# A change to a kernel

A Trainium2 kernel in Tile. Each change is traced through the code before it is run; then its result is given, and at the end why.

## The inputs

From the reference program:

~~~python
D_MODEL = 1024
BATCH = 1
SEQ = 1024
DEPTH = 1
GRID_W = 64
CTX_LEN = 256
HEAD_DIM = 64
ROPE_THETA = 10000.0
NORM_EPS = 1e-6
F32 = jnp.float32
A_HEADS = 4
A_QK = HEAD_DIM
A_V = 2 * HEAD_DIM
A_QBLOCK = 128
B_HEADS = 4
B_DK = HEAD_DIM // 2
B_DV = HEAD_DIM
B_GATE_RANK = 16
B_GATE_TAU = 16.0
B_CHUNK = 64
C_HEADS = 4
C_DH = HEAD_DIM
NA_ROWS = 8
NA_COLS = 16
A_WIDTH = A_HEADS * A_V
B_WIDTH = B_HEADS * B_DV
C_WIDTH = C_HEADS * C_DH
MIX_WIDTH = A_WIDTH + B_WIDTH + C_WIDTH
IN_SIZES = (A_HEADS * 2 * A_QK, A_HEADS * 2 * A_QK, A_WIDTH,
            B_HEADS * B_DK, B_HEADS * B_DK, B_WIDTH, B_WIDTH, 2 * B_GATE_RANK,
            C_WIDTH, C_WIDTH, C_WIDTH)
IN_WIDTH = sum(IN_SIZES)
N_GROUPS = 4
EXPERTS_PER_GROUP = 8
N_EXPERTS = N_GROUPS * EXPERTS_PER_GROUP
TOP_K = 2
EXPERT_HIDDEN = 512
MOE_BLOCK = 128
kernel_name = 'hybrid_prefix_diffusion_trunk'
_drawn_inputs = setup_inputs
def setup_inputs(seed: int = 0) -> dict:
    key = jax.random.key(seed)
    ks = jax.random.split(key, 23)
    D = D_MODEL
    def nrm(k, shape, s):
        return jax.random.normal(k, shape, F32) * s
    return {
        'x': nrm(ks[0], (BATCH, SEQ, D), 1.0),
        'c': nrm(ks[1], (BATCH, D), 1.0),
        'ctx': nrm(ks[2], (BATCH, CTX_LEN, D), 1.0),
        'c_ctx': nrm(ks[3], (D,), 1.0),
        'w_mod': nrm(ks[4], (DEPTH, D, 6 * D), 0.5 * D ** -0.5),
        'b_mod': nrm(ks[5], (DEPTH, 6 * D), 0.02),
        'norm1_g': 1.0 + nrm(ks[6], (DEPTH, D), 0.02),
        'norm2_g': 1.0 + nrm(ks[7], (DEPTH, D), 0.02),
        'w_in': nrm(ks[8], (DEPTH, D, IN_WIDTH), D ** -0.5),
        'w_out': nrm(ks[9], (DEPTH, MIX_WIDTH, D), MIX_WIDTH ** -0.5),
        'diff_lambda': nrm(ks[10], (DEPTH, 4, A_QK), 0.1),
        'diff_sub_g': 1.0 + nrm(ks[11], (DEPTH, A_V), 0.02),
        'gla_w_decay': nrm(ks[12], (DEPTH, 2, B_GATE_RANK, B_HEADS * B_DK), B_GATE_RANK ** -0.5),
        'gla_b_decay': nrm(ks[13], (DEPTH, 2, B_HEADS * B_DK), 0.1),
        'gla_norm_g': 1.0 + nrm(ks[14], (DEPTH, B_DV), 0.02),
        'na_rel_bias': nrm(ks[15], (DEPTH, C_HEADS, 2 * NA_ROWS - 1, 2 * NA_COLS - 1), 0.02),
        'w_router_group': nrm(ks[16], (DEPTH, D, N_GROUPS), D ** -0.5),
        'b_router_group': nrm(ks[17], (DEPTH, N_GROUPS), 0.01),
        'w_router_expert': nrm(ks[18], (DEPTH, D, N_EXPERTS), D ** -0.5),
        'b_router_expert': nrm(ks[19], (DEPTH, N_EXPERTS), 0.01),
        'w_expert_up': nrm(ks[20], (DEPTH, N_EXPERTS, D, 2 * EXPERT_HIDDEN), D ** -0.5),
        'w_expert_down': nrm(ks[21], (DEPTH, N_EXPERTS, EXPERT_HIDDEN, D), EXPERT_HIDDEN ** -0.5),
        'final_g': 1.0 + nrm(ks[22], (D,), 0.02),
    }
def setup_inputs(seed=0):
    import zlib
    import numpy as np
    out = dict(_drawn_inputs(seed))
    spreads = {}
    factors = {'norm1_g': 8.0,
     'norm2_g': 4.216,
     'diff_lambda': 3.938,
     'diff_sub_g': 29.65,
     'gla_w_decay': 2.784,
     'gla_b_decay': 7.327,
     'gla_norm_g': 8.0,
     'na_rel_bias': 184.585,
     'b_router_group': 21.416,
     'b_router_expert': 21.74,
     'final_g': 24.428}
    for name, (base, spread) in spreads.items():
        noise = np.random.default_rng([zlib.crc32(name.encode()), seed]).standard_normal(out[name].shape)
        drawn = base * np.exp(spread * noise) if base else spread * noise
        out[name] = jnp.asarray(drawn.astype(out[name].dtype))
    for name, factor in factors.items():
        out[name] = (out[name] * factor).astype(out[name].dtype)
    return out
~~~

## The kernel

This version passes the check below. Parts that the changes do not touch are left out, as marked.

~~~python
import numpy as np
from contextlib import ExitStack
import concourse.bass as bass
import concourse.tile as tile
from concourse import mybir
from concourse.bass import ds
F32 = mybir.dt.float32
F32R = mybir.dt.float32r
I32 = mybir.dt.int32
U32 = mybir.dt.uint32
AF = mybir.ActivationFunctionType
OP = mybir.AluOpType
AX = mybir.AxisListType
PSUM = bass.MemoryType.PSUM
DRAM = bass.MemoryType.DRAM
D = 1024
T = 1024
L = 256
TL = T + L
NT = 8
NTL = 10
EPS = 1e-6
E = 32
# ... lines 24 to 26 left out
RW = 14
NOV = 16
TCH = [(0, 512), (512, 512), (1024, 256)]
NSLOT = (E + NOV) * CAP
def stage_names():
    return ["mod", "proj", "b", "c", "a", "out", "route", "moe"]
def body(nc, tc, d, tap=None, upto=None):
# ... lines 34 to 38 left out
    def dmab(t, src):
        nc.sync.dma_start(t, src)
    G = ctx.enter_context(tc.tile_pool(name="G", bufs=1))
    DR = ctx.enter_context(tc.tile_pool(name="DR", bufs=1, space=DRAM))
# ... lines 43 to 50 left out
    X1 = DR.tile([T, D], F32, name="X1")
# ... lines 52 to 55 left out
    def rsqrt_steps(v, r, t, eng):
        ri, vi = r.bitcast(I32), v.bitcast(I32)
        yield eng.tensor_scalar(ri, vi, -0.5, 1597463007.0, op0=OP.mult, op1=OP.add)
        for _ in range(3):
            yield eng.tensor_mul(t, r, r)
            if eng is nc.vector:
                yield eng.scalar_tensor_tensor(t, t, -0.5, v, op0=OP.mult, op1=OP.mult)
                yield eng.scalar_tensor_tensor(r, t, 1.5, r, op0=OP.add, op1=OP.mult)
            else:
                yield eng.tensor_mul(t, t, v)
                yield eng.tensor_scalar(t, t, -0.5, 1.5, op0=OP.mult, op1=OP.add)
                yield eng.tensor_mul(r, r, t)
    def run(g):
        for _ in g:
            pass
    def rsqrt(v, r, t, eng=nc.vector):
        run(rsqrt_steps(v, r, t, eng))
# ... lines 73 to 133 left out
    def mod_sums(i, a):
        for k in range(8):
# ... lines 136 to 140 left out
            else:
# ... lines 142 to 146 left out
                else:
                    pr = scratch[k // 2 % 2 if i == 0 else k % 4]
                    nc.scalar.activation(pr, w, AF.Copy, scale=c1)
                    o = scratch[2] if i == 0 else a[1]
                    nc.gpsimd.tensor_add(o, o, pr)
# ... lines 152 to 176 left out
    def x_scale(t0, sq):
# ... lines 178 to 182 left out
        yield from rsqrt_steps(v_, rt[:, 0, t0:t1], rt[:, 1, t0:t1], nc.vector)
# ... lines 184 to 186 left out
    pq = {x: pj1.tile([128, 512], F32, name="pj") for x in QKP}
# ... lines 188 to 211 left out
    run(mod_sums(0, sums))
    run(x_scale(0, [x_square(t) for t in range(4)]))
    wh0, wl0 = load_w(QB)
    load_x(4, NTL)
    run(x_scale(4, [x_square(t) for t in range(4, 8)]))
    run(x_scale(8, [x_square(t) for t in range(8, 10)]))
# ... lines 218 to 220 left out
    for n_, (k, ci) in enumerate(steps):
# ... lines 222 to 233 left out
        if r == 5 and i < 3:
            run(more)
# ... lines 236 to 250 left out
    PJ = ExitStack()
    pj = PJ.enter_context(tc.tile_pool(name="pj", bufs=3, space=PSUM))
# ... lines 253 to 258 left out
    def proj_t(wh, wl, c, t0, n):
        ps = pj.tile([128, 512], F32, name="pj")
# ... lines 261 to 269 left out
    def proj_k(wh, wl, t, n):
        ps = pj.tile([128, 512], F32, name="pj")
# ... lines 272 to 279 left out
    def job_rb(wh, wl):
        for t in range(NT):
            ps = yield from proj_k(wh, wl, t, 256)
# ... lines 283 to 294 left out
    def job_vg(wh, wl):
        for t in range(NTL):
            ps = yield from proj_k(wh, wl, t, 288)
# ... lines 298 to 300 left out
    def job_tok(dst, off):
        def f(wh, wl):
            for t in range(NTL):
                ps = yield from proj_k(wh, wl, t, 256)
# ... lines 305 to 309 left out
    def job_c(isq):
        def f(wh, wl):
            for c in range(2):
                for t0, n in TCH[:2 if isq else 3]:
                    ps = yield from proj_t(wh, wl, c * 128, t0, n)
# ... lines 315 to 329 left out
    def job_a(isq, p):
        def f(wh, wl):
            for t0, n in TCH[:2 if isq else 3]:
                pa = yield from proj_t(wh, wl, 0, t0, n)
                yield 1.3 * n / 512
                pb = yield from proj_t(wh, wl, 128, t0, n)
                if t0 < T:
                    C_, S_ = st["cos"][:, t0:t0 + n], st["sin"][:, t0:t0 + n]
                    rs = []
                    for x, y, op in ((pa, pb, OP.subtract), (pb, pa, OP.add)):
# ... lines 340 to 344 left out
                        rs.append(t1)
# ... lines 346 to 374 left out
    def chain():
# ... lines 376 to 378 left out
        w, job, before = nxt, job_rb, None
# ... lines 380 to 388 left out
        yield from last_steps()
# ... lines 390 to 400 left out
        live = set(range(len(gens)))
# ... lines 402 to 407 left out
    run(take(8 * 2.6))
    run(take(10 * 2.9))
# ... lines 410 to 412 left out
    mm = SM.enter_context(tc.tile_pool(name="mm", bufs=1))
    PB = ExitStack()
    pb = PB.enter_context(tc.tile_pool(name="pb", bufs=1, space=PSUM))
    def gen_m():
# ... lines 417 to 423 left out
        for q in range(8):
            a = [mm.tile([128, 512], F32, name=f"acc{z}", bufs=2 - z) for z in range(2)]
            for k in range(8):
# ... lines 427 to 437 left out
                else:
                    pr = mm.tile([128, 512], F32, name="pr")
                    nc.scalar.activation(pr, wm[:, 1], AF.Copy, scale=cact[:, k, 0:1])
                    nc.gpsimd.tensor_add(a[1], a[1], pr)
# ... lines 442 to 460 left out
    def gen_s():
# ... lines 462 to 498 left out
        dmab(grow, bass.AP(tensor=d["gla_g"].tensor, offset=d["gla_g"].offset, ap=[[0, 128], [0, 4], [1, 64]]))
# ... lines 500 to 509 left out
        for z in range(2):
# ... lines 511 to 516 left out
            tot.append(t_)
            dec.append(e_)
# ... lines 519 to 521 left out
        def part(n_):
            z, (c0, c1, seq) = flat[n_]
# ... lines 524 to 536 left out
        def update(z, c, kt):
            pk = pb.tile([128, 256], F32, name="po", bufs=1)
            for h in range(4):
                nc.tensor.matmul(pk[32 * h:32 * h + 32, 0:64], lhsT=kt[:, 32 * h:32 * h + 32],
                                 rhs=vb[:, c, 64 * h:64 * h + 64], start=True, stop=True, skip_group_check=True)
            if prev[z] is None:
                cur = bs.tile([128, 64], F32, name="s0")
                nc.vector.tensor_copy(cur, pk[:, 0:64])
            else:
                after = c + 1 if z == 0 else c - 1
                if c >= 8:
                    after = 0 if z == 0 else 7
                cur = S8[z][:, after, :]
                nc.vector.scalar_tensor_tensor(cur, prev[z], dec[z][:, c, :], pk[:, 0:64], op0=OP.mult, op1=OP.add)
            prev[z] = cur
# ... lines 552 to 554 left out
        for n_, (z, (c0, c1, seq)) in enumerate(flat):
            for i, c in enumerate(seq):
# ... lines 557 to 565 left out
                if wait:
                    update(*wait)
# ... lines 568 to 571 left out
        update(*wait)
# ... lines 573 to 575 left out
    def gen_l():
# ... lines 577 to 583 left out
        for i in range(2):
            q_ = bl.tile([128, 4, N], F32, name=f"qbd{i}", bufs=1)
            nc.gpsimd.memset(q_, 0.0)
            qbd.append(q_)
# ... lines 588 to 662 left out
        def queries(g):
            qx = []
            for z in range(2):
# ... lines 666 to 675 left out
                qx.append(eqf)
            return qx
        def out(g, qx):
            AT = state["AT"]
            oB = bl.tile([128, GT, 256], F32, name="oB")
            for c in range(GT):
                cg = g * GT + c
                sb = []
                for z in range(2):
# ... lines 685 to 687 left out
                    sb.append(s_.rearrange("p h v -> p (h v)"))
# ... lines 689 to 699 left out
        def readout(g):
# ... lines 701 to 707 left out
            for n_, _ in enumerate(rsqrt_steps(sB, rB[:, 0], rB[:, 1], nc.vector)):
# ... lines 709 to 725 left out
        def late(gens):
            for g_ in gens:
                yield from g_
# ... lines 729 to 731 left out
        for n_, (g, lv, hm) in enumerate(levels):
            nxt_ = prep(*levels[n_ + 1], n_ + 1) if n_ + 1 < len(levels) else None
            yield 1
            if hm == 32:
                run(tail)
# ... lines 737 to 748 left out
    def gen_c():
# ... lines 750 to 753 left out
        def load_heads(hp_):
            kk = c2.tile([128, 2, TL], F32R, name="ckk", bufs=1)
            master = c2.tile([128, 2, 513], F32, name="master", bufs=1)
            for j in range(2):
                h = 2 * hp_ + j
                dmab(kk[:, j, :].bitcast(F32), CK[:, h])
                pr = d["rpb"][h]
                dmab(master[:, j, :], bass.AP(tensor=pr.tensor, offset=pr.offset, ap=[[31, 8], [1, 16], [1, 513]]))
# ... lines 762 to 860 left out
    def wout_hi(k, hi, raw):
        nc.scalar.copy(hi[:, k, :], raw)
    late = {}
    def wout(row, t0):
        o1, x1 = late["o1"], late["x1"]
        hi = o1.tile([128, 2, D], F32R, name="whh", bufs=2)
        lo = o1.tile([128, 2, D], F32R, name="whl", bufs=2)
        for k in range(2):
            wout_load(row + 128 * k, x1[:, t0 + k, :], late["m2"], True)
            wout_part(k, hi, lo, x1[:, t0 + k, :])
        return hi, lo
    def gen_o(rows_of, hi, lo, last=False):
        o1, x1 = late["o1"], late["x1"]
        for t in range(NT):
            mix = rows_of(t)
            mh = o1.tile([128, 2, 128], F32R, name="mh", bufs=2)
            ml = o1.tile([128, 2, 128], F32R, name="ml", bufs=2)
            nc.scalar.copy(mh, mix)
            nc.vector.tensor_sub(ml, mix, mh.bitcast(F32))
            for n in range(2):
                cs = slice(512 * n, 512 * n + 512)
                ps = pj.tile([128, 512], F32, name="pj")
                for k in range(2):
                    nc.tensor.matmul(ps, lhsT=mh[:, k, :], rhs=hi[:, k, cs], start=(k == 0), stop=False)
                    nc.tensor.matmul(ps, lhsT=mh[:, k, :], rhs=lo[:, k, cs], start=False, stop=False)
# ... lines 886 to 892 stand in the diff
    Rp = ExitStack()
    A = ExitStack()
    O1 = ExitStack()
    qtl = {}
    def load_q(t, g):
        q = qtl[t, g] = late["aq"].tile([128, 2, 4, 128], F32R, name="aq")
        for z in range(2):
            src = QS[2 * z:2 * z + 2].rearrange("z i q t -> (z i) q t")[:, 4 * g:4 * g + 4, t * 128:(t + 1) * 128]
            for half in range(2):
                dmab(q[64 * half:64 * half + 64, z].bitcast(F32), src)
    def last_steps():
        ST.__exit__(None, None, None)
        HP.__exit__(None, None, None)
        late["xp"] = xp = Xp.__enter__()
        late["tabs"] = (xp.tile([128, 192], F32, name="iot"), xp.tile([128, 2, NT], F32, name="gate"),
                        xp.tile([128, NT, 9], F32, name="gmx"), xp.tile([128, 2, NT], F32, name="eid"),
                        xp.tile([128, 2, NT], F32, name="rk"), xp.tile([128, E], I32, name="sidx"),
                        xp.tile([128, E], I32, name="gidx"), xp.tile([128, NOV], I32, name="sido"),
                        xp.tile([128, NOV], I32, name="gido"), xp.tile([1, NOV], I32, name="bexp"),
                        xp.tile([1, 1], I32, name="novt"), xp.tile([128, NT, 36], F32, name="lg"),
                        xp.tile([128, E], F32, name="run"), xp.tile([128, E], F32, name="acc"),
                        xp.tile([128, 2], I32, name="g01"))
        aps = [A.enter_context(tc.tile_pool(name=f"ap{h}", bufs=1)) for h in range(4)]
        late["aq"] = A.enter_context(tc.tile_pool(name="aq", bufs=2))
        late["x1"] = x1 = O1.enter_context(tc.tile_pool(name="x1", bufs=1)).tile([128, NT, D], F32, name="x1")
        late["o1"] = o1 = O1.enter_context(tc.tile_pool(name="o1", bufs=1))
# ... lines 919 to 921 left out
        def load_x1(t0, t1):
            for t in range(t0, t1):
                dmab(x1[:, t, :], d["x"][t * 128:(t + 1) * 128, :])
# ... lines 925 to 937 left out
        yield from g
# ... lines 939 to 954 left out
    run(gen_o(lambda t: mixC[:, :, t * 128:(t + 1) * 128], *late["wC"], True))
# ... lines 956 to 964 left out
    V = nc.vector
    a2 = A.enter_context(tc.tile_pool(name="a2", bufs=2))
    pa1 = A.enter_context(tc.tile_pool(name="pa1", bufs=1, space=PSUM))
    pa2 = A.enter_context(tc.tile_pool(name="pa2", bufs=2, space=PSUM))
    O2 = ExitStack()
    rws.extend(Rp.enter_context(tc.tile_pool(name=f"rw{i}", bufs=1, side="right")) for i in range(RE))
    w1 = O2.enter_context(tc.tile_pool(name="w1", bufs=1, side="right"))
    w2 = O2.enter_context(tc.tile_pool(name="w2", bufs=2, side="right"))
    def apt():
        return pa2.tile([128, 512], F32, name="apt")
    lamv = w1.tile([128, 4, 64], F32, name="lamv")
    dl = d["dlam"]
    dmab(lamv, bass.AP(tensor=dl.tensor, offset=dl.offset, ap=[[0, 128], [64, 4], [1, 64]]))
# ... lines 978 to 989 left out
    m2b = w2.tile([128, D], F32, name="hT", bufs=1)
    dmab(m2b, mrow(0))
    wah = w1.tile([128, 4, D], F32R, name="wah")
    wal = w1.tile([128, 4, D], F32R, name="wal")
    m3r = w1.tile([128, D], F32, name="m3r")
    m4 = w1.tile([128, D], F32, name="m4")
    dmab(m3r, mrow(1))
    dmab(m4, mrow(2))
    g2 = w2.tile([128, D], F32, name="h2")
    dmab(g2, bcast_rows(d["norm2_g"], D))
    nc.gpsimd.tensor_scalar(m4, m4, 1.0, None, op0=OP.add)
    nc.gpsimd.tensor_mul(m4, m4, g2)
    wr = w1.tile([128, 8, 36], F32, name="wr")
    dmab(wr, d["wr"])
    br = w1.tile([128, 36], F32, name="br")
    dmab(br, bcast_rows(d["br"], 36))
    cid = w1.tile([128, 2, NT], F32, name="cid")
    dmab(cid, d["dest"])
    tri = w1.tile([128, 128], F32, name="tri")
    dmab(tri, d["tri"])
    one = w1.tile([128, 128], F32, name="one")
    nc.gpsimd.memset(one, 1.0)
    nc.gpsimd.memset(run_, 0.0)
    nc.gpsimd.memset(acc, 8192.0)
    mcol = w1.tile([128, 3, 8], F32, name="mcol")
    for i in range(2):
        dmab(mcol[:, i, :], bass.AP(tensor=mrf.tensor, offset=mrf.offset + (1 + i) * D, ap=[[1, 128], [128, 8]]))
# ... lines 1017 to 1023 stand in the diff
        for k in range(8):
            nc.tensor.matmul(pl[:, :36], lhsT=one, rhs=w3[:, k, :], start=(k == 0), stop=(k == 7))
        V.tensor_add(br, pl[:, :36], br)
    PIECES = [(0, 512), (512, 512), (1024, 256)]
# ... lines 1028 to 1036 stand in the diff
            self.h, self.t = h, t
            self.s, self.p, self.spare = [None, None], [None, None], [None, None]
    def a_scores(u, m):
        q = qtl[u.t, u.h // 2]
        i = 2 * (u.h % 2) + m
        k = kk[2 * u.h + m]
        S = St[m]
        u.s[m] = sv = S[:, :TL]
        u.spare[m] = S[:, TL:]
        for o, n in PIECES:
            nc.tensor.matmul(sv[:, o:o + n], lhsT=q[:, 0, i, :], rhs=k[:, o:o + n], start=True, stop=False)
            nc.tensor.matmul(sv[:, o:o + n], lhsT=q[:, 1, i, :], rhs=k[:, o:o + n], start=False, stop=True)
        V.tensor_reduce(u.nm[:, m:m + 1], sv, axis=AX.X, op=OP.max, negate=True)
    def a_exp(u, m):
        u.p[m] = p_ = a2.tile([128, TL], F32, name=f"p{m}")
        accu = tl[u.t].ss[:, 1, u.h:u.h + 1] if m == 0 else u.nm[:, 3:4]
        nc.scalar.activation(p_, u.s[m], AF.Exp, bias=u.nm[:, m:m + 1], accum_out=accu)
    def a_mix(u):
        nm, (p0, p1) = u.nm, u.p
        V.reciprocal(nm[:, 4:5], nm[:, 3:4])
        V.scalar_tensor_tensor(nm[:, 5:6], nm[:, 4:5], neglam, tl[u.t].ss[:, 1, u.h:u.h + 1], op0=OP.mult, op1=OP.mult)
        V.scalar_tensor_tensor(p0, p1, nm[:, 5:6], p0, op0=OP.mult, op1=OP.add)
    def a_trans(u, c0, nn):
        if c0 == 0:
            u.eT = a2.tile([128, TL], F32, name="eT")
        pt = apt()
        for i in range(nn):
            k = c0 + i
            nc.tensor.transpose(pt[:, i * 128:(i + 1) * 128], u.p[0][:, k * 128:(k + 1) * 128], ident)
        nc.scalar.copy(u.eT[:, c0 * 128:(c0 + nn) * 128], pt[:, :nn * 128])
    def a_values(u, po):
        u.po = po
        for k in range(NTL):
            nc.tensor.matmul(po[:, :128], lhsT=u.eT[:, k * 128:(k + 1) * 128], rhs=va[u.h][:, k, :],
                             start=(k == 0), stop=(k == NTL - 1))
    def a_out(u):
        T_ = tl[u.t]
        if u.h == 0:
            T_.oA = w2.tile([128, 4, 128], F32, name="oA")
        nc.scalar.copy(T_.oA[:, u.h, :], u.po[:, :128])
        jk = a2.tile([128, 128], F32, name="jk")
        nc.scalar.activation(jk, T_.oA[:, u.h, :], AF.Square, accum_out=T_.ss[:, 0, u.h:u.h + 1])
    class Til:
# ... lines 1080 to 1086 stand in the diff
            ss = self.ss[:, :, a:b]
            v = self.small("nv", [4])[:, :b - a]
            r = self.small("nr", [2, 4])[:, :, :b - a]
            W = self.eng
            if W is V:
                yield V.scalar_tensor_tensor(v, ss[:, 1], EPS, ss[:, 1], op0=OP.mult, op1=OP.mult)
                yield V.scalar_tensor_tensor(v, ss[:, 0], 1.0 / 128, v, op0=OP.mult, op1=OP.add)
            else:
                yield W.tensor_mul(v, ss[:, 1], ss[:, 1])
                yield W.tensor_scalar(v, v, EPS, None, op0=OP.mult)
                yield W.tensor_scalar(r[:, 1], ss[:, 0], 1.0 / 128, None, op0=OP.mult)
                yield W.tensor_add(v, v, r[:, 1])
            yield from rsqrt_steps(v, r[:, 0], r[:, 1], W)
            for h in range(a, b):
                yield W.tensor_scalar(self.oA[:, h, :], self.oA[:, h, :], r[:, 0, h - a:h - a + 1], None, op0=OP.mult)
        def mixt(self, a=0, b=4):
            if a == 0:
                self.x1 = w2.tile([128, D], F32, name="x1t", bufs=3)
                dmab(self.x1, X1[self.t * 128:(self.t + 1) * 128, :])
            pt = apt()
            for h in range(a, b):
                nc.tensor.transpose(pt[:, h * 128:(h + 1) * 128], self.oA[:, h, :], ident)
            if a == 0:
                self.m = w2.tile([128, 512], F32, name="mT", bufs=1)
                self.mh = w2.tile([128, 512], F32R, name="mh", bufs=1)
                self.ml = w2.tile([128, 512], F32R, name="ml", bufs=1)
# ... lines 1113 to 1115 left out
        def low(self, a=0, b=4, eng=nc.gpsimd):
            cs = slice(128 * a, 128 * b)
            eng.tensor_sub(self.ml[:, cs], self.m[:, cs], self.mh[:, cs].bitcast(F32))
# ... lines 1119 to 1125 left out
        def add_x1(self, ps):
            self.h2 = w2.tile([128, D], F32, name="h2")
            self.s2 = self.small("s2h", [2])
            for n in range(2):
                cs = slice(512 * n, 512 * n + 512)
                x = self.x1[:, cs]
                V.tensor_add(x, ps[:, cs], x)
                nc.scalar.activation(self.h2[:, cs], x, AF.Square, accum_out=self.s2[:, n:n + 1])
                self.ht(n)
        def proj(self, n, ps=None):
            ps = apt()[:, :256] if ps is None else ps
            cs = slice(256 * n, 256 * n + 256)
            for k in range(4):
                a, b = self.mh[:, 128 * k:128 * k + 128], self.ml[:, 128 * k:128 * k + 128]
                nc.tensor.matmul(ps, lhsT=a, rhs=wah[:, k, cs], start=(k == 0), stop=False)
                nc.tensor.matmul(ps, lhsT=a, rhs=wal[:, k, cs], start=False, stop=False)
                nc.tensor.matmul(ps, lhsT=b, rhs=wah[:, k, cs], start=False, stop=(k == 3))
            if self.t < NT - 2:
                ev = self.small("pev", [256])
                nc.scalar.copy(ev, ps)
                nc.gpsimd.tensor_add(self.x1[:, cs], ev, self.x1[:, cs])
            else:
                V.tensor_add(self.x1[:, cs], ps, self.x1[:, cs])
        def square(self):
            self.h2 = w2.tile([128, D], F32, name="h2")
            self.s2 = self.small("s2", [1])
            nc.scalar.activation(self.h2, self.x1, AF.Square, accum_out=self.s2)
        def norm2(self):
            last = self.t == NT - 1
            W = V if last else nc.gpsimd
            h2, s2 = self.h2, self.s2
            r2 = self.r2 = self.small("r2", [2])
            x = self.x1
            if last:
                yield W.tensor_scalar(s2[:, 0:1], s2[:, 0:1], s2[:, 1:2], 1.0 / D, op0=OP.add, op1=OP.mult)
# ... lines 1161 to 1167 stand in the diff
                yield W.tensor_add(h2, h2, m3r)
                nc.gpsimd.dma_start(H2[self.t * 128:(self.t + 1) * 128, :], h2)
                nc.gpsimd.dma_start(X1[self.t * 128:(self.t + 1) * 128, :], x)
        def late_h2(self):
            h2, x, r = self.h2, self.x1, self.r2[:, 0:1]
            rows = slice(self.t * 128, (self.t + 1) * 128)
            C = 640
            for a, b in ((0, 320), (320, C)):
                nc.scalar.activation(h2[:, a:b], x[:, a:b], AF.Copy, scale=r)
                nc.gpsimd.tensor_mul(h2[:, a:b], h2[:, a:b], m4[:, a:b])
                nc.gpsimd.tensor_add(h2[:, a:b], h2[:, a:b], m3r[:, a:b])
            V.scalar_tensor_tensor(h2[:, C:], x[:, C:], r, m4[:, C:], op0=OP.mult, op1=OP.mult)
            V.tensor_add(h2[:, C:], h2[:, C:], m3r[:, C:])
            nc.scalar.dma_start(H2[rows, :], h2)
            nc.scalar.dma_start(X1[rows, :], x)
        def ht(self, g, pt=None, eng=None):
            if g == 0:
                self.hT = (w2.tile([128, D], F32, name="hT", bufs=1) if self.t < NT - 2 else
                           a2.tile([128, TL], F32, name="p1")[:, :D]).rearrange("p (a b) -> p a b", a=8)
            pt = apt() if pt is None else pt
            for i in range(4):
                k = 4 * g + i
                nc.tensor.transpose(pt[:, i * 128:(i + 1) * 128], self.x1[:, k * 128:(k + 1) * 128], ident)
            hT = self.hT[:, 4 * g:4 * g + 4, :].rearrange("p a b -> p (a b)")
            if eng is None:
                nc.scalar.copy(hT, pt)
            else:
                eng.tensor_copy(hT, pt)
        def router_mm(self, pl):
            for k in range(8):
                nc.tensor.matmul(pl[:, :36], lhsT=self.hT[:, k, :], rhs=wr[:, k, :], start=(k == 0), stop=(k == 7))
        def router_add(self, pl):
            return V.scalar_tensor_tensor(lg[:, self.t, :], pl[:, :36], self.r2[:, 0:1], br, op0=OP.mult, op1=OP.add)
        def router(self, pl):
            self.router_mm(pl)
            self.router_add(pl)
        def ttr(self, out, a, b, op0, op1, init, acc_):
            return V.tensor_tensor_reduce(out=out, in0=a, in1=b, op0=op0, op1=op1, scale=1.0, scalar=init, accum_out=acc_)
        def choose(self):
            t = self.t
            l = lg[:, t, :]
            mx, gi = gmx[:, t, 0:1], self.small("gi", [1])
            f = self.small("fm", [3, E])
            yield V.tensor_reduce(mx, l[:, 0:4], axis=AX.X, op=OP.max)
            yield V.tensor_scalar(f[:, 0, :4], l[:, 0:4], mx, -99.0, op0=OP.is_equal, op1=OP.mult)
            yield self.ttr(f[:, 0, :4], f[:, 0, :4], cio[:, :4], OP.add, OP.min, 3.0e38, gi)
            lm = self.small("lm", [E])
            yield V.tensor_scalar(lm, cgrp, gi, 3.0e38, op0=OP.is_equal, op1=OP.mult)
            yield V.scalar_tensor_tensor(lm, lm, -3.0e38, l[:, 4:], op0=OP.add, op1=OP.add)
            m1, m2 = gmx[:, t, 1:2], gmx[:, t, 2:3]
            e1_, e2_ = eid[:, 0, t:t + 1], eid[:, 1, t:t + 1]
            yield V.max(gmx[:, t, 1:9], lm)
            yield V.tensor_scalar(f[:, 0], lm, m1, -99.0, op0=OP.is_equal, op1=OP.mult)
            yield V.tensor_scalar(f[:, 1], lm, m2, -99.0, op0=OP.is_equal, op1=OP.mult)
            yield self.ttr(f[:, 0], f[:, 0], cio[:, :E], OP.add, OP.min, 3.0e38, e1_)
            yield V.tensor_add(f[:, 1], f[:, 1], cio[:, :E])
            self.oh = [self.small(f"oh{j}", [E], 3) for j in range(2)]
            self.B = [self.small(f"tB{j}", [E], 3) for j in range(2)]
            yield V.tensor_scalar(f[:, 2], f[:, 1], e1_, 999.0, op0=OP.is_equal, op1=OP.mult)
            yield V.tensor_scalar(self.oh[0], cio99, e1_, None, op0=OP.is_equal)
            yield self.ttr(f[:, 2], f[:, 2], f[:, 1], OP.add, OP.min, 3.0e38, e2_)
            yield V.tensor_scalar(self.B[0], cio99, e1_, cid[:, 0, t:t + 1], op0=OP.is_equal, op1=OP.mult)
            yield V.tensor_scalar(self.oh[1], cio99, e2_, None, op0=OP.is_equal)
        def rank0(self, pw):
            self.pre = pw[:, 0:E]
            nc.tensor.matmul(self.pre, lhsT=one, rhs=run_, start=True, stop=False)
        def rank(self, pw=None):
            if pw is not None:
                self.rank0(pw)
            for j in range(2):
                nc.tensor.matmul(self.pre, lhsT=tri, rhs=self.oh[j], start=False, stop=(j == 1))
            for j in range(2):
                nc.gpsimd.tensor_add(run_, run_, self.oh[j])
        def place(self):
            r = [rk[:, j, self.t:self.t + 1] for j in range(2)]
            self.A = [self.small(f"tA{j}", [128]) for j in range(2)]
            for j in range(2):
                yield self.ttr(self.small("lm", [E]), self.oh[j], self.pre, OP.mult, OP.add, 0.0, r[j])
            yield V.tensor_scalar(self.B[1], cio99, eid[:, 1, self.t:self.t + 1], cid[:, 1, self.t:self.t + 1],
                                  op0=OP.is_equal, op1=OP.mult)
            for j in range(2):
                yield V.tensor_scalar(self.A[j], cio, r[j], None, op0=OP.is_equal)
        def table(self, pt, out=None):
            for j in range(2):
                nc.tensor.matmul(pt[:, :E], lhsT=self.A[j], rhs=self.B[j], start=(j == 0), stop=(j == 1))
            V.tensor_add(acc if out is None else out, pt[:, :E], acc)
    units = [Unit(t, h) for t in range(NT) for h in range(4)]
    tl = [Til(t) for t in range(NT)]
    NU = len(units)
    queue = []
    PA, PB = 8, 1
    def pump(n):
        while queue and n:
            try:
                next(queue[0])
                n -= 1
            except StopIteration:
                queue.pop(0)
    def finish(g):
        while g in queue:
            pump(1)
    LAGS = dict(norm=1, mixt=3, p0=4, p1=5, p2=6, p3=7, norm2=7, ht0=8, ht1=9, router=10, rank=12, table=14)
    plan = {}
# ... lines 1271 to 1281 stand in the diff
            plan.setdefault(4 * t + 4 + l_, {})[k_] = tl[t]
    ET = mybir.EngineType
    with tc.manual_schedule(engines={ET.PE, ET.DVE, ET.Activation}):
        t4, t5, t6, t7 = tl[4:]
        raws = {}
        for i in range(NU + 2):
            u = units[i] if i < NU else None
            u1 = units[i - 1] if 1 <= i <= NU else None
            u2 = units[i - 2] if i >= 2 else None
            todo = plan.get(i, {})
            if u:
                if u.h == 0:
                    tl[u.t].ss = w2.tile([128, 2, 4], F32, name="ss")
                if u.h % 2 == 0 and (u.t, u.h // 2) not in qtl:
                    load_q(u.t, u.h // 2)
                u.nm = a2.tile([128, 6], F32, name="nm", bufs=4)
            if u:
                a_scores(u, 0)
            if u2:
                a_trans(u2, 0, 4)
# ... lines 1302 to 1309 stand in the diff
            if u1:
                a_mix(u1)
            if u2:
                a_trans(u2, 8, 2)
            if u:
                a_exp(u, 0)
                a_exp(u, 1)
            if 1 <= i <= 4:
                wout_hi(i - 1, wah, raws[i - 1])
            if 2 <= i <= 5:
                wout_lo(i - 2, wah, wal, raws[i - 2])
            for n in range(4):
                if f"p{n}" in todo:
                    todo[f"p{n}"].proj(n)
            if i == NU + 1:
                run(t7.norm(0, 3))
                t6.proj(3, St[1][:, 512:768])
                t6.square()
                run(t6.norm2())
# ... lines 1329 to 1334 stand in the diff
                a_out(u2)
            if "mixt" in todo:
                todo["mixt"].mixt()
                todo["mixt"].low()
            if "ht0" in todo:
                todo["ht0"].ht(0)
            if "ht1" in todo:
                todo["ht1"].ht(1)
            if "rank" in todo:
                t_ = todo["rank"]
                finish(t_.g1)
                t_.rank(u.spare[1] if u else St[0][:, TL:])
                t_.g2 = t_.place()
                queue.append(t_.g2)
            if "router" in todo:
                t_ = todo["router"]
                t_.router(apt())
                t_.g1 = t_.choose()
                queue.append(t_.g1)
            if "table" in todo:
                finish(todo["table"].g2)
                todo["table"].table(apt())
            if "norm" in todo:
                run(todo["norm"].norm())
            if "norm2" in todo:
                todo["norm2"].square()
                run(todo["norm2"].norm2())
        def side(main, fill):
            for _ in main:
                next(fill, None)
        def seq(*gens):
            for g in gens:
                yield from g
        pr, pr2 = St[1][:, 0:512], St[0][:, 1024:1536]
        spare = [St[1][:, 512:1024], St[1][:, 1024:1536]]
        def ps_():
            spare.append(spare.pop(0))
            return spare[-1]
        def tables(*tls):
            for t_ in tls:
                t_.rank(ps_())
                yield
            for t_ in tls:
                yield from t_.place()
            for t_ in tls:
                t_.table(ps_())
                yield
        def later(f):
# ... lines 1383 to 1389 stand in the diff
            next(n3)
            next(rest, None)
        t7.low(0, 3, V)
        side(n3, rest)
        t7.proj_heads(St[0], 0, 0, 3)
        t7.mixt(3, 4)
        t7.low(3, 4, V)
# ... lines 1397 to 1414 stand in the diff
        t7.rank(ps_())
        run(t7.place())
        t7.table(ps_(), sidx)
        def slot_rows(s_, g_):
            V.tensor_scalar(g_, s_, 1024 * 8 + T - 1, None, op0=OP.bitwise_and)
        V.tensor_scalar(g01, sidx[:, 0:2], T - 1, None, op0=OP.bitwise_and)
        slot_rows(sidx, gidx)
        ptot = ps_()[:, :E]
        nc.tensor.matmul(ptot, lhsT=one, rhs=run_, start=True, stop=True)
        V.tensor_copy(run_, ptot)
    A.__exit__(None, None, None)
    if upto == "out":
        out_tap("lg", lg)
        out_tap("H2", H2)
    O2.__exit__(None, None, None)
    def overflow_tables():
        def bc(ap2, n):
            return ap2[:, :, None].to_broadcast([128, NT, n])
        def rt_(name, shape, dt=F32, bufs=1):
            return e1.tile([128] + shape, dt, name=name, bufs=bufs)
        ge = rt_("ge", [NT, 4])
        V.tensor_tensor(ge, lg[:, :, 0:4], bc(gmx[:, :, 0], 4), op=OP.subtract)
        yield
        nc.scalar.activation(ge, ge, AF.Exp)
        yield
        pg = rt_("pg", [NT])
        V.tensor_reduce(pg, ge, axis=AX.X, op=OP.add)
# ... lines 1442 to 1450 left out
        V.tensor_scalar(ds_, dd, 1.0, None, op0=OP.add)
# ... lines 1452 to 1460 left out
        ci32 = rt_("ci32", [E], I32)
        V.tensor_scalar(ci32, run_, 127.0, None, op0=OP.add)
        yield
        V.tensor_scalar(ci32, ci32, 7, None, op0=OP.arith_shift_right)
        yield
        ob = rt_("ob", [E])
# ... lines 1467 to 1470 left out
        oin = rt_("oin", [E])
        one_ = rt_("one_", [E])
        nc.gpsimd.memset(one_, 1.0)
        yield
        V.tensor_tensor_scan(oin, one_, ob, 0.0, op0=OP.mult, op1=OP.add)
        yield
        oex = rt_("oex", [E])
        V.tensor_sub(oex, oin, ob)
        yield
        V.tensor_copy(novt, oin[0:1, E - 1:E])
        yield
        be = e1.tile([1, NOV, E], F32, name="be")
        V.tensor_tensor(be, oin[0:1, None, :].to_broadcast([1, NOV, E]), cio[0:1, :NOV, None].to_broadcast([1, NOV, E]),
# ... lines 1484 to 1486 left out
        V.tensor_reduce(bs, be, axis=AX.X, op=OP.add)
        yield
        V.tensor_scalar(bs, bs, float(E - 1), None, op0=OP.min)
# ... lines 1490 to 1492 left out
        OH = rt_("OH", [NT, E])
        col = rt_("col", [2, NT])
        for j in range(2):
            V.tensor_tensor(OH, cio99[:, None, :].to_broadcast([128, NT, E]), bc(eid[:, j, :], E), op=OP.is_equal)
            yield
            V.tensor_tensor(OH, OH, oex[:, None, :].to_broadcast([128, NT, E]), op=OP.mult)
# ... lines 1499 to 1506 left out
        V.tensor_scalar(ri, ri, 7, None, op0=OP.arith_shift_right)
# ... lines 1508 to 1534 left out
        V.tensor_scalar(sido, ptf, 8192.0, None, op0=OP.add)
# ... lines 1536 to 1538 left out
    rws = [Ex.enter_context(tc.tile_pool(name=f"rw{i}", bufs=1)) for i in range(RE, RW)] + rws
# ... lines 1540 to 1547 left out
    def e_load(src, n):
        out = []
        for kk in range(n):
            if early:
                raw = early.pop(0)
# ... lines 1553 to 1592 left out
    def e_scatter(py, si_, last=False):
# ... lines 1594 to 1601 left out
    blocks = [x for e in range(E) for x in ((0, e), (1, e - 1)) if x[1] >= 0] + [(1, E - 1)]
    stream = [(b, k) for b, (kind, e) in enumerate(blocks) for k in range((8, 4)[kind])]
    loaded, pieces, xs, sgs, acts, scat = {}, {}, {}, {}, {}, []
    def load_block(b):
        kind, e = blocks[b]
        src = (d["w_up"], d["w_down"])[kind][e].rearrange("(k p) f -> p k f", p=128)
# ... lines 1608 to 1616 left out
    with tc.manual_schedule(engines={ET.PE, ET.DVE, ET.Activation}):
        extra = {}
        for b, (kind, e) in enumerate(blocks):
            j0 = stream.index((b, 0))
            if kind == 1:
                before = j0 - 4 if e < E - 1 else j0
                extra.setdefault(before, []).append(("h", e, 0))
            if kind == 0 and e:
                prev = max(i for i in range(b) if blocks[i][0] == 0)
                jn = stream.index((prev + 1, 0)) if prev + 1 < b else j0
                extra.setdefault(jn + (1 if jn < j0 else 0), []).append(("x", e, 0))
                extra.setdefault(jn + (2 if jn < j0 else 0), []).append(("x", e, 1))
# ... lines 1629 to 1638 left out
        for j, (b, k) in enumerate(stream):
            kind, e = blocks[b]
            for what, e_, g in extra.get(j, ()):
# ... lines 1642 to 1644 left out
                else:
# ... lines 1646 to 1648 left out
                    if g == 1 and e_ + 2 < E:
# ... lines 1650 to 1660 left out
            if kind == 1 and k == 3:
                i_ = e_scatter(ps, sU[:, e:e + 1], e == E - 1)
                for p_ in scat:
                    tc.declare_no_dep(i_.ins, p_.ins, reason="rows of other tokens or choices")
                scat.append(i_)
# ... lines 1666 to 1668 left out
    for t in range(0, NT, 2):
        x2 = ring()
        rws.pop()
        dmab(x2, X1.rearrange("(t p) f -> p t f", p=128)[:, t:t + 2, :])
        xts += [x2[:, 0, :], x2[:, 1, :]]
    fg = ring()[:, 0, :]
    rws.pop()
    dmab(fg, bcast_rows(d["final_g"], D))
    nov = nc.values_load(novt[0:1, 0:1], min_val=0, max_val=NOV)
    with tc.For_i(0, nov, 1) as i:
        ev = nc.values_load(bexp[0:1, ds(i, 1)], engines=[mybir.EngineType.SP], min_val=0, max_val=E - 1)
# ... lines 1680 to 1688 left out
        for k, w in enumerate(e_load(d["w_up"][ds(ev, 1)].rearrange("o (k p) f -> p (o k) f", p=128), 4)):
            e_mm(pu, k, 8, split(w), x)
        e_turn(e_silu(pu), 4, *act, 0)
        py = pd.tile([128, D], F32, name="epy")
# ... lines 1693 to 1699 left out
    for t in range(NT):
        yts.append(ring())
# ... lines 1702 to 1715 left out
    def f_rsqrt(a, b):
# ... lines 1717 to 1719 left out
        yield from rsqrt_steps(s_, r3[:, 0, a:b], r3[:, 1, a:b], nc.vector)
# ... lines 1721 to 1730 left out
    with tc.manual_schedule(engines={ET.DVE}):
        for g in (f_sum(0), f_sum(1), f_rsqrt(0, 2), f_out(0), f_sum(2), f_out(1), f_sum(3), f_rsqrt(2, 4), f_out(2), f_sum(4),
                  f_out(3), f_sum(5), f_rsqrt(4, 6), f_out(4), f_sum(6), f_out(5), f_rsqrt(6, 7), f_sum(7), f_out(6),
                  f_rsqrt(7, 8), f_out(7)):
            run(g)
# ... lines 1736 to 1742 left out
for _s in _SIZES:
    _OFF.append(_OFF[-1] + _s)
def _columns():
    o = dict(zip(("qa", "ka", "va", "qb", "kb", "vb", "rb", "gb", "qn", "kn", "vn"), _OFF))
# ... lines 1747 to 1759 left out
    for _, c in parts:
        offs.append(n)
# ... lines 1762 to 1764 left out
def _constants():
# ... lines 1766 to 1775 left out
    for hm in (1, 2, 4, 8, 16):
        r = p[:, None] % 32
        masks.append((r // (2 * hm) == q[None] // (2 * hm)) & (r // hm != q[None] // hm))
# ... lines 1779 to 1792 left out
    c["iota"] = np.tile(np.concatenate([io, io[:E] - 99, io[:E] // 8 - 99]), (128, 1)).astype(f4)
# ... lines 1794 to 1796 left out
def prepare(x, c, ctx, c_ctx, w_mod, b_mod, norm1_g, norm2_g, w_in, w_out, diff_lambda, diff_sub_g, gla_w_decay,
# ... lines 1798 to 1801 left out
    o = dict(_constants())
# ... lines 1803 to 1828 left out
    o["w_up"] = con(a["w_expert_up"][0])
    o["w_down"] = con(a["w_expert_down"][0])
    return o
def kernel(**inputs):
    import concourse.bacc as bacc
    from concourse.bass_utils import run_bass_kernel_spmd
# ... lines 1835 to 1844 left out
~~~

## The check

Each version is built for the chip and then run in the instruction-level simulator with its race detector on. The run must end, and the outputs must be finite and agree with the reference within bounds. A version can fail by a data race, a semaphore race, a deadlock, NaN or inf, wrong values, a read of memory that it has not written, or a refusal by the build. The simulator fills memory that was never written with NaN and refuses most reads of bytes that still belong to an earlier tile. Tile gives a tile its slot at its first write; tiles of one tag take their slots in the order in which the code first writes them, while other ready work may be reordered; a deadlock over slots is found when the kernel is built.

## Change 1, to the kernel above

~~~diff
--- before.py
+++ after.py
@@ -886,7 +886,7 @@
                     nc.tensor.matmul(ps, lhsT=ml[:, k, :], rhs=hi[:, k, cs], start=False, stop=(k == 1))
                 nc.vector.tensor_add(x1[:, t, cs], ps, x1[:, t, cs])
                 if last and n:
-                    dmab(X1[t * 128:(t + 1) * 128, :], x1[:, t, :])
+                    nc.gpsimd.dma_start(X1[t * 128:(t + 1) * 128, :], x1[:, t, :])
                 yield 1.3
     Xp = tc.tile_pool(name="Xp", bufs=1)
     RE, rws, early = 2, [], []
@@ -1017,7 +1017,7 @@
     dmab(mcol[:, 2, :], d["g2T"])
     nc.gpsimd.tensor_scalar(mcol[:, 1, :], mcol[:, 1, :], 1.0, None, op0=OP.add)
     nc.gpsimd.tensor_mul(mcol[:, 1, :], mcol[:, 1, :], mcol[:, 2, :])
-    w3 = w2.tile([128, D], F32, name="h2")[:, :288].rearrange("p (a b) -> p a b", a=8)
+    w3 = w2.tile([128, D], F32, name="x1t", bufs=3)[:, :288].rearrange("p (a b) -> p a b", a=8)
     nc.gpsimd.tensor_mul(w3, wr, mcol[:, 0, :, None].to_broadcast([128, 8, 36]))
     nc.gpsimd.tensor_mul(wr, wr, mcol[:, 1, :, None].to_broadcast([128, 8, 36]))
     def router_bias(pl):
@@ -1028,9 +1028,6 @@
     def ring():
         rws.append(rws.pop(0))
         return rws[-1].tile([128, 2, D], F32, name="wraw")
-    for i in range(RE):
-        early.append(rws[i].tile([128, 2, D], F32, name="wraw"))
-        dmab(early[i], d["w_up"][0].rearrange("(k p) f -> p k f", p=128)[:, 2 * i:2 * i + 2, :])
     St = [pa1.tile([128, 1536], F32, name=f"S{m}") for m in range(2)]
     class Unit:
         def __init__(self, t, h):
@@ -1080,7 +1077,7 @@
         def __init__(self, t):
             self.t = t
             self.ss = None
-            self.eng = nc.gpsimd if t < NT - 1 else V
+            self.eng = nc.gpsimd if t < NT - 4 else V
         def small(self, name, shape, bufs=2):
             return w2.tile([128] + shape, F32, name=name, bufs=bufs)
         def norm(self, a=0, b=4):
@@ -1161,7 +1158,7 @@
                 yield W.tensor_scalar(s2[:, 0:1], s2[:, 0:1], EPS, None, op0=OP.add)
             else:
                 yield W.tensor_scalar(s2, s2, 1.0 / D, EPS, op0=OP.mult, op1=OP.add)
-            yield from rsqrt_steps(s2[:, 0:1], r2[:, 0:1], r2[:, 1:2], W)
+            yield from rsqrt_steps(s2[:, 0:1], r2[:, 0:1], r2[:, 1:2], V if self.t > NT - 4 else W)
             if not last:
                 yield W.tensor_scalar(h2, x, r2[:, 0:1], None, op0=OP.mult)
                 yield W.tensor_mul(h2, h2, m4)
@@ -1271,11 +1268,11 @@
     for t in range(NT):
         lags = dict(LAGS)
         if t == NT - 4:
-            lags.update(table=99)
+            lags = dict(norm=1, mixt=2, p0=3, p1=4, p2=5, p3=6, norm2=6, ht0=7, ht1=8, router=9, rank=11, table=12)
         if t == NT - 3:
-            lags.update(ht0=8, ht1=8, router=99, rank=99, table=99)
+            lags = dict(norm=1, mixt=2, p0=3, p1=4, p2=5, p3=5, norm2=5, ht0=6, ht1=6, router=7)
         if t == NT - 2:
-            lags = dict(norm=1, mixt=3, p0=4, p1=4)
+            lags = dict(norm=1, mixt=2, p0=3)
         if t == NT - 1:
             lags = {}
         for k_, l_ in lags.items():
@@ -1302,8 +1299,11 @@
                 a_trans(u2, 4, 4)
             if u:
                 a_scores(u, 1)
-            if i == 1:
+            if i == 3:
                 router_bias(u.spare[1])
+            if 8 <= i < 8 + RE:
+                early.append(rws[i - 8].tile([128, 2, D], F32, name="wraw"))
+                dmab(early[-1], d["w_up"][0].rearrange("(k p) f -> p k f", p=128)[:, 2 * i - 16:2 * i - 14, :])
             if i < 4:
                 raws[i] = w2.tile([128, D], F32, name="h2")
                 wout_load(128 * i, raws[i], m2b)
@@ -1329,6 +1329,7 @@
             if u2:
                 a_values(u2, apt())
             if i == NU:
+                t6.proj(1)
                 t6.proj(2)
             pump(PA + PB)
             if u2:
@@ -1383,7 +1384,8 @@
             f()
             yield
         t7.mixt(0, 3)
-        t5.router_mm(pr)
+        t6.ht(0)
+        t6.ht(1)
         rest = seq(*queue)
         n3 = t7.norm(3, 4)
         for _ in range(5):
@@ -1397,18 +1399,18 @@
         t7.proj_heads(St[0], 1, 0, 3)
         t7.proj_heads(St[0], 0, 3, 4)
         t7.proj_heads(St[0], 1, 3, 4)
-        t6.ht(0)
-        t6.ht(1)
-        fill = seq(rest, later(lambda: t5.router_add(pr)), t5.choose(), later(lambda: t4.table(ps_())))
+        t6.router_mm(pr2)
+        t5.rank(ps_())
+        fill = seq(rest, t5.place(), later(lambda: t6.router_add(pr2)), t6.choose())
         for _ in range(12):
             next(fill, None)
         t7.add_x1(St[0])
-        t6.router_mm(pr2)
-        fill = seq(fill, later(lambda: t6.router_add(pr2)), t6.choose())
         side(t7.norm2(), fill)
         t7.router_mm(pr)
         t7.router_add(pr)
-        fill = seq(fill, tables(t5, t6))
+        run(fill)
+        t6.rank(ps_())
+        fill = seq(later(lambda: t5.table(ps_())), t6.place(), later(lambda: t6.table(ps_())))
         side(t7.choose(), fill)
         t7.late_h2()
         run(fill)
~~~

### Trace

1. The hunks, in order.
   - `gen_o`: the last X1 store moves from the sync queue to `nc.gpsimd.dma_start`.
   - `w3`: leaves tag `h2` (2 slots) for tag `x1t` (3 slots).
   - The two early `w_up[0]` loads leave the setup. They return inside the loop at `8 <= i < 8 + RE`.
   - `Til.eng`: V now serves t = 4..7, before only t = 7.
   - `norm2`: the rsqrt runs on V for t = 5, 6, 7.
   - Lags: t = 4, 5, 6 get new dicts, which move `mixt`, the projections, `ht`, `router`, `rank` and `table`.
   - `router_bias` moves from i = 1 to i = 3 and writes `u.spare[1]` (St[1], columns 1280 on).
   - `t6.proj(1)` is added at i = NU.
   - Tail: t5's router goes, and t6's transposes, router and choose, t5's rank and place, and the tables are reordered.

2. X1 store. Source and destination are both F32, so no cast is involved, and the Trainium skill lets a GpSimd-issued DMA do a plain copy. The later reader is `dmab(self.x1, X1[...])` on another queue. Two queues have no order of their own, but X1 is a tile of pool `DR`, so the tracked dependency puts a semaphore between them. That wait closes the question.

3. Does `w3` in `x1t` disturb the slots? First writes of that tag are now w3, t0 (i = 7), t1 (i = 11), t2 (i = 15). Tile t2 needs w3's slot, and w3's last reader is `router_bias` at i = 3, so it is free. Tag `h2` now starts g2, raws[0], raws[1], and so on. g2 was read by the GpSimd multiply into m4 before the loop, and raws[2] waits for `wout_lo(0)` at i = 2. That needs raws[0], `wah` and `wal`, none of which depends on raws[2].

4. `router_bias` at i = 3 issues after `a_scores(u, 1)`. Its `start=True` clears the written-bits of the third bank of St[1], but the score groups there have already had their `stop=True`, and clearing touches bits, not data. The first reader of the updated `br` is t0's router at i = 4 + 10 = 14.

5. Early loads. i = 8 gives `rws[0]` and slice 0:2; i = 9 gives `rws[1]` and slice 2:4. These are the same tiles and slices as before with RE = 2. `early` is filled long before `e_load` pops it, so the indices hold.

6. V for norm, t = 4..6. The `if W is V` branch uses `scalar_tensor_tensor` on [128, 4] SBUF tiles, and `rsqrt_steps` has a V branch too. All operands are in SBUF, legal on VectorE.

7. The plan, with i = 4t + 4 + lag.
   - t3 (default): norm 17, mixt 19, p0 20, p1 21, p2 22, p3 23, norm2 23, ht0 24, ht1 25, router 26, rank 28, table 30.
   - t4: norm 21, mixt 22, p0 23, p1 24, p2 25, p3 26, norm2 26, ht0 27, ht1 28, router 29, rank 31, table 32.
   - t5: norm 25, mixt 26, p0 27, p1 28, p2 29, p3 29, norm2 29, ht 30, router 31.
   - t6: norm 29, mixt 30, p0 31.

   Does one key at one i get overwritten by two tiles? No pair coincides, so no stage is dropped.

8. Do the single-slot tiles survive the shift? `mixt` makes `mT`, `mh` and `ml`, each `bufs=1`. `proj(n)` reads `self.mh` and `self.ml` for every n, so t's slots are released only after t's `proj(3)`.
   - t0 to t1: t0 p3 is at 11 and t1 mixt at 11. In one trip the `p{n}` loop stands above `mixt`, so release precedes reuse.
   - t4 to t5: p3 at 26, mixt at 26, the same order, fine.
   - t5 to t6: p3 at 29, mixt at 30, fine.
   - t3 to t4: t3 p3 is at 23 but t4 mixt is at 22. The reuse stands one trip before the last read. Formerly t4's mixt was at 23, just below the p3 call.

9. Is t3 to t4 only a delay? t4's `low()` at i = 22 makes the first write of its `ml`: `eng.tensor_sub(self.ml[:, cs], ...)` on GpSimd. That write waits for release of t3's `ml`, whose last reader is t3's `proj(3)` at i = 23. GpSimd could wait harmlessly if PE reached that `proj(3)` unaided.

10. PE at i = 23. The loop `for n in range(4): if f"p{n}" in todo: todo[f"p{n}"].proj(n)` takes n = 0 first: plan[23]["p0"] is t4. It takes n = 3 last: plan[23]["p3"] is t3. So t4's `proj(0)`, with `lhsT=b` from t4's `ml`, precedes t3's `proj(3)` on PE. The block is `manual_schedule` with `ET.PE`, so PE keeps code order.

11. The cycle: t4.proj(0) waits for t4's `ml`. That write waits for the one slot held by t3's `ml`. The slot waits for t3.proj(3), which stands behind t4.proj(0) on PE. No timing breaks it. `mh` has the same cycle; its writing line is left out, but `ml` alone is enough. Could a second slot exist? `name="ml", bufs=1` rules it out.

12. Remaining places, briefly. t6's projections: p0 at 31, p1 and p2 at i = 32, p3 at i = 33, each once. t5's `rank` in the tail needs `self.oh`. t5's choose enters the queue at i = 31 behind t4's place (5 steps); two pumps of 9 give it 13 of its 15 steps, and five `next(rest, None)` calls follow, so `oh` exists and is filled. t5's `self.pre` comes from a `ps_()` region. The following `ps_()` goes to t6 only after `run(fill)` has issued t5's place, so the ranks are read first.

13. Weighing. Every other change closes. The riskiest-looking ones, the `w3` tag and the DMA queue move, are held by slot order and tracked dependencies. The slot cycle at i = 22/23 is present on every schedule and involves only printed lines. Such a slot deadlock is expected to surface when the kernel is built, before any value is computed.

Verdict before the run: it deadlocks (chance of passing: 4 in 100).

### Result

The version deadlocked.

~~~text
DeadlockException: Deadlock detected!
Tile wraw_10179 (needed by I-10180, InstDMACopy from kernel.py::40) is waiting for a slot of tag 'wraw' (without tag= or offset=, a tile's tag is its name) of pool 'rw0' (bufs=1); all of that tag's slots are held by wraw_6962.
Tile wraw_10181 (needed by I-10182, InstDMACopy from kernel.py::40) is waiting for a slot of tag 'wraw' (without tag= or offset=, a tile's tag is its name) of pool 'rw1' (bufs=1); all of that tag's slots are held by wraw_7033.
Tile x1t_9213 (needed by I-9214, InstDMACopy from kernel.py::40) is waiting for a slot of tag 'x1t' (without tag= or offset=, a tile's tag is its name) of pool 'w2' (bufs=3); all of that tag's slots are held by x1t_8035, x1t_8345, x1t_8766.
Tile mh_8353 (needed by I-8356, InstTensorCopy from kernel.py::1112) is waiting for a slot of tag 'mh' (without tag= or offset=, a tile's tag is its name) of pool 'w2' (bufs=1); all of that tag's slots are held by mh_8043.
Tile apt_8403 (needed by I-8404, InstMatmult from kernel.py::1062) is waiting for a slot of tag 'apt' (without tag= or offset=, a tile's tag is its name) of pool 'pa2' (bufs=2); all of that tag's slots are held by apt_8381, apt_8387.
Tile aq_8905 (needed by I-8906, InstDMACopy from kernel.py::40) is waiting for a slot of tag 'aq' (without tag= or offset=, a tile's tag is its name) of pool 'aq' (bufs=2); all of that tag's slots are held by aq_8493, aq_8691.
If the tiles on a line above must be live at the same time, raise bufs= for their tag or give some of them another tag.
  line 1843, in kernel: with tile.TileContext(nc) as tc:
~~~

## Trying a fix

Steps 8 to 11 found it: `mh_8353`, wanted at kernel line 1112, is tile 4's, and holder `mh_8043` is tile 3's. The repair puts tile 4's `mixt` in trip 23, below tile 3's `p3`, yet finishes tile 4's `p3` by trip 26 for tile 5's `mixt`.

~~~diff
--- before.py
+++ after.py
@@ -1269,5 +1269,5 @@
         lags = dict(LAGS)
         if t == NT - 4:
-            lags = dict(norm=1, mixt=2, p0=3, p1=4, p2=5, p3=6, norm2=6, ht0=7, ht1=8, router=9, rank=11, table=12)
+            lags = dict(norm=1, mixt=3, p0=4, p1=5, p2=6, p3=6, norm2=6, ht0=7, ht1=8, router=9, rank=11, table=12)
         if t == NT - 3:
             lags = dict(norm=1, mixt=2, p0=3, p1=4, p2=5, p3=5, norm2=5, ht0=6, ht1=6, router=7)
~~~

Tile 4 now has `mixt` 23, `p0` 24, `p1` 25, `p2` and `p3` 26. Each single-slot handover has its last projection above the next `mixt`, and no plan key collides. The new risk is two projections in trip 26 through two `apt` and two `pev` slots; tile 5 has that shape in trip 29. A fault in the reordered tail, hidden until now, weighs more, though its ranks, places and tables recount cleanly. Chance of passing: 86 in 100.

The patched version passed the check.

The run confirms that one lag line is enough: tile 4's `mixt` returns to trip 23 and the other hunks of the change stay. It does not show them correct on a chip, where the patched version was not run. The patch cures the fault. It gives up the earlier `mixt` and first projections of tile 4 and puts its `p2` and `p3` together in trip 26. The message does not number its tiles, but `mixt` makes an `x1t` and then an `mh`, and the ids pair `x1t_8345` with `mh_8353` and, one tile earlier, `x1t_8035` with `mh_8043`. Line 1112, which writes `mh`, is left out.

## Why change 1 failed

The deciding rule comes from the code and the stated slot rule: on an engine held to written order, a one-slot tile's last read must not stand behind work that waits, directly or through other engines, for the next tile's first write. Before change 1, t4's mixt lag of 3 put it at i = 23, below t3's p3 in the same trip, so the last read of the slot stood ahead of its reuse.

PE stops even earlier than step 10 has it. Line 1062 is the transpose in `a_trans`, which in trip 23 stands before the projections. The two `apt` tiles in its way likely wait for their `nc.scalar.copy` into `u.eT`, queued on Activation behind the `mh` copy, whose engine is not printed. Either way t3's `proj(3)` is never reached.

On a chip. The build stops while the instructions are being ordered, so no program exists and nothing reaches a chip.

The trace in hindsight. The forecast was right. Step 8 decided it: "t3 p3 is at 23 but t4 mixt is at 22", and the recount agrees. Steps 9 to 11 build a valid cycle from printed lines through `ml` and t4's `proj(0)`, but the message names `mh` and shows PE held at a transpose of `a_trans`, before t4's `proj(0)`. Step 11's remark about `mh` holds too, since t4's `proj(0)` also reads `self.mh`; PE is only stopped before it gets there. The remaining lag numbers and the 13 of 15 count in step 12 hold. The deadlock itself settled none of the value questions in steps 4 or 12; the patched version keeps those lines and passed the check.

To carry over. When per-tile lags in a software-pipelined loop are changed, compare, for each `bufs=1` tag, the trip of the old tile's last read with the trip of the next tile's first write, for every pair of neighbouring tiles of which one has new lags. In a shared trip, compare the written order too. Where the write comes first, look whether the last read stands, on an engine held to written order, behind work that waits, directly or through other engines and their queues, for that write: if it does, the build deadlocks.
